# Two decoder layers: mixed attention, state-space heads, cross-attention, routed experts

A Trainium2 kernel in raw Bass, and a series of changes to it. Each change is traced through the code, then its result is given.

Each engine runs its own stream with a loop over DEPTH = 2 layers, and ordering between engines is by explicit semaphores. The sync queue loads weights into a ring of SLOTS = 6 slots, TensorE multiplies into eight PSUM banks, ScalarE and VectorE empty the banks and do norms, softmax and gating, and GpSimd loads parameters and computes the reciprocal roots. Each bank has a pair of counters: bank_full is raised when a job has been written, and bank_read when it has been read; `free`, `full` and `copied` turn a job's place in its bank into the counts to wait for. A layer runs the memory projection, two attention families and state-space heads, then cross-attention, then a routed expert stage in NQ = 8 quads of four experts, with further passes when an expert has more tokens than CAP = 32.

## The inputs

The reference program's inputs, by name, type and shape:

~~~text
x: float32 [1, 256, 1024]
mem: float32 [1, 256, 1024]
norm1_g: float32 [2, 1024]
w_in: float32 [2, 1024, 3084]
fox_fgate_b: float32 [2, 4]
fox_qn_g: float32 [2, 64]
fox_kn_g: float32 [2, 64]
dil_qn_g: float32 [2, 64]
dil_kn_g: float32 [2, 64]
ssd_conv_w: float32 [2, 4, 1024]
ssd_conv_b: float32 [2, 1024]
ssd_dt_bias: float32 [2, 8]
ssd_A_log: float32 [2, 8]
ssd_D: float32 [2, 8]
ssd_norm_g: float32 [2, 512]
w_out: float32 [2, 1024, 1024]
norm2_g: float32 [2, 1024]
mem_norm_g: float32 [2, 1024]
xa_wq: float32 [2, 1024, 1024]
xa_wkv: float32 [2, 1024, 2048]
xa_qn_g: float32 [2, 256]
xa_kn_g: float32 [2, 256]
xa_wo: float32 [2, 1024, 1024]
norm3_g: float32 [2, 1024]
router_wg: float32 [2, 1024, 4]
router_bg: float32 [2, 4]
router_we: float32 [2, 1024, 32]
router_be: float32 [2, 32]
exp_w1: float32 [2, 32, 1024, 512]
exp_w3: float32 [2, 32, 1024, 512]
exp_w2: float32 [2, 32, 512, 1024]
~~~

## The kernel

This version passes the check below. Parts that the changes do not touch are left out, as marked.

~~~python
from contextlib import ExitStack
import concourse.bass as bass
from concourse import mybir
F32 = mybir.dt.float32
I32 = mybir.dt.int32
ALU = mybir.AluOpType
ACT = mybir.ActivationFunctionType
AX = mybir.AxisListType
P = 128
DEPTH, S, D = 2, 256, 1024
NT = S // P
KC = D // P
HD, NH = 64, 4
SH, SP_, SI = 8, 64, 512
XC = 1024
XH, XD = 4, 256
NE, FF = 32, 512
QUAD = 4
CAP = P // QUAD
NQ = NE // QUAD
NG, EPG = 4, 8
EPS = 1e-6
BIG = 1e30
C_FQK, C_FV, C_DQK, C_DV, C_Z, C_XBC, C_DT = 0, 512, 772, 1284, 1540, 2052, 3076
T_FV, T_FF, T_DQK, T_DV, T_Z, T_DT, T_W = 512, 768, 772, 1284, 1540, 2052, 2060
ROWS = {}
# ... lines 27 to 32 left out
ROWS_W = _o
CONST = {}
# ... lines 35 to 39 left out
CONST_W = _o
SLOTS = 6
UNIT = 4096
DENSE = ([("kv", i) for i in range(4)] + [("xbc", 0), ("xbc", 1), ("dt", 0), ("fqk", 0), ("fv", 0), ("dqk", 0),
         ("dv", 0), ("z", 0)] + [("w_out", 0), ("w_out", 1), ("wq", 0), ("wq", 1), ("wo", 0), ("wo", 1)])
DENSE_TURNS = len(DENSE) // SLOTS
assert DENSE_TURNS * SLOTS == len(DENSE)
MOE_UNITS = 12
MOE_TURNS = MOE_UNITS // SLOTS
IN_COLS = {"fqk": (C_FQK, 512), "fv": (C_FV, 260), "dqk": (C_DQK, 512), "dv": (C_DV, 256), "z": (C_Z, 512),
           "dt": (C_DT, 8)}
IN_DEST = {"fqk": 0, "fv": T_FV, "dqk": T_DQK, "dv": T_DV, "z": T_Z, "dt": T_DT}
IN_ORDER = ("dt", "fqk", "fv", "dqk", "dv", "z")
HEADS = [(fam, h) for fam in ("fox", "dil") for h in range(NH)]
L_AHEAD = 2
# ... lines 55 to 87 left out
NB = 8
# ... lines 89 to 101 left out
    return place, uses
PLACE, USES = plan_banks()
LAST_USE = {"kv": lambda i: ("kv", i, 1), "xbc": lambda i: ("xbc", 2 * i + 1), "w_out": lambda i: ("out1", i, 1),
            "wq": lambda i: ("q", i, 1), "wo": lambda i: ("out2", i, 1)}
N_PARAMS = 4 + 3 + len(ROWS) + 2
V_STEPS, A_STEPS, G_STEPS = 128, 2, 12
V_MOE = 4
G_X, G_MEM, G_2, G_3 = 0, 1, 2, 3
def last_use(unit):
    kind, i = unit
    return LAST_USE[kind](i) if kind in LAST_USE else ("in", kind, 1)
def trunk(nc, a, out):
    with ExitStack() as ctx:
        def sb(name, shape, dt=F32):
            return ctx.enter_context(nc.sbuf_tensor(name, shape, dt))
        per_layer = {}
        def sem(name, n=0):
            s = ctx.enter_context(nc.semaphore(name))
            per_layer[s] = n
            return s
        def at(s, l, n):
            return l * per_layer[s] + n
        ring = sb("ring", [P, SLOTS, UNIT])
        X = sb("X", [P, NT, D])
        H = sb("H", [P, NT, KC, P])
        HT = sb("HT", [P, KC, S])
        XBC = sb("XBC", [P, KC, S])
        proj = sb("proj", [P, NT * T_W])
        XBCp = sb("XBCp", [P, KC * (S + 3)])
        XS = sb("XS", [P, NT, SI])
        Y = sb("Y", [P, NT, SI])
        FQ = sb("FQ", [P, NT, 2 * NH, HD + 2])
        FQT = sb("FQT", [P, 2 * NH, S])
        DQT = sb("DQT", [P, 4, S])
        KT = sb("KT", [P, KC, S])
        VM = sb("VM", [P, NT, D])
        SCO = sb("SCO", [P, 2, NT, S])
# ... lines 139 to 151 left out
        DL = sb("DL", [P, NT, 12])
        DTs = sb("DTs", [P, NT, SH])
        CUM = sb("CUM", [P, NT, 12])
# ... lines 155 to 161 left out
        def view(buf, off, *shape):
            n = 1
            for x in shape:
                n *= x
            v = buf[:, off:off + n]
            if len(shape) == 1:
                return v
            names = "abcd"[:len(shape)]
            return v.rearrange(f"p ({' '.join(names)}) -> p {' '.join(names)}", **dict(zip(names, shape)))
        def ring_view(s, w):
            return view(ring[:, s, :], 0, KC, w)
# ... lines 173 to 176 left out
        MN = view(XBCp, 0, NT, KC, P)
        xin = view(XBCp, 0, KC, S + 3)
        MT = XBC[:, :, :]
        mixT = H[:, :, :, :].rearrange("p t c q -> p (t c q)").rearrange("p (c s) -> p c s", c=KC)
        Q_tm = view(proj, 0, NT, D)
        QT = HT[:, :, :]
# ... lines 183 to 197 left out
        CB = view(fqt_flat, 1024, 2, 3 * P)
        Yf = Y[:, :, :].rearrange("p t n -> p (t n)")
        PT = view(Yf, 0, 2, 2 * S)
        junk = (sq, Yf)
        XG = view(proj, 0, KC, P)
        SEL = view(proj, 1024, NT, QUAD, CAP)
        SELG = view(proj, 1280, NT, QUAD, CAP)
        SELT = view(proj, 1536, S)
        HID = view(proj, 1792, 4, P)
        SIGM = view(proj, 2304, FF)
        HIDT = view(proj, 2816, 4, P)
        YS = XS[:, :, :].rearrange("p t n -> p (t n)")
        def c_(name, *shape):
            o, w = CONST[name]
            return view(con, o, *(shape or (w,)))
        def r_(name, *shape):
            o, w = ROWS[name]
            return view(row, o, *(shape or (w,)))
        def bc(ap, *shape):
            return ap.unsqueeze(len(ap.shape)).to_broadcast([P, *shape])
        ident, tri = c_("ident"), c_("tri")
        ones = tri[:, P:2 * P]
        bank = [ctx.enter_context(nc.psum_tensor(f"bank{b}", [P, 512], F32)) for b in range(NB)]
        B_GATH, B_SELT, B_UP, B_HIDT, B_DOWN, B_SCAT = (0, 1), 2, (3, 4), 5, (6, 7), (0, 1, 3, 4)
# ... lines 222 to 254 left out
        decays = sem("decays", SH)
        M_ready = sem("M_ready", SH)
        y_head = sem("y_head", SH - 1)
        z_exp = sem("z_exp", NT)
        Y_ready = sem("Y_ready", NT)
        xmax = sem("xmax", 2 * XH)
        xprobs = sem("xprobs", 2 * XH)
        g_shift, g_exp = sem("g_shift", 1), sem("g_exp", 1)
        e_shift, e_exp = sem("e_shift", 1), sem("e_exp", 1)
        chosen_ready = sem("chosen_ready", 1)
        units_used = sem("units_used")
        sel_ready, selg_ready = sem("sel_ready"), sem("selg_ready")
        gath_full, XG_ready = sem("gath_full"), sem("XG_ready")
        selt_full, SELT_ready = sem("selt_full"), sem("SELT_ready")
        up_exp, hid_ready = sem("up_exp"), sem("hid_ready")
        hidt_full, HIDT_ready = sem("hidt_full"), sem("HIDT_ready")
        YS_ready = sem("YS_ready")
        scat_full = sem("scat_full")
        v_moe = sem("v_moe")
        x_out = sem("x_out")
        def bk(job):
            return bank[PLACE[job][0]]
        def full(job, l):
            b, k = PLACE[job]
            return bank_full[b], at(bank_full[b], l, k + 1)
        def free(job, l):
            b, k = PLACE[job]
            return bank_read[b], at(bank_read[b], l, k + 1)
        def copied(job, l):
            b, k = PLACE[job]
            return bank_read[b], at(bank_read[b], l, k + 2)
        def filled(job):
            return bank_full[PLACE[job][0]]
        def read(job):
            return bank_read[PLACE[job][0]]
        def plain(eng):
            eng.wait_ge(const_in, 16)
        def load_passes(eng, l):
            return eng.value_load(passes_i[0:1, bass.ds(l, 1)], min_val=0, max_val=8 * DEPTH)
        def moe_quads(eng, l, quad, head=None, new_pass=None):
            before = load_passes(eng, l)
            if head:
                head(0, before * NQ)
            with eng.Fori(1 if head else 0, NQ) as q:
                quad(q, before * NQ + q)
            eng.wait_ge(passes_known, at(passes_known, l, 2))
            plain(eng)
            more = eng.snap(load_passes(eng, l + 1) - before)
            with eng.If(more > 1):
                with eng.Fori(1, more) as ps:
                    if new_pass:
                        new_pass()
                    with eng.Fori(0, NQ) as q:
                        quad(q, (before + ps) * NQ + q)
        block = ctx.enter_context(nc.Block())
        @block.sync
        def _(sp):
            sp.dma_start(X[:, :, :], a["x"][0].rearrange("(t p) d -> p t d", p=P)).then_inc(x_in, 16)
            sp.dma_start(con[:, :], a["const"]).then_inc(const_in, 16)
            def dense(kind, i, l):
                name = {"kv": "xa_wkv", "wq": "xa_wq", "w_out": "w_out", "wo": "xa_wo"}.get(kind, "w_in")
                c0, w = IN_COLS.get(kind, (C_XBC if kind == "xbc" else 0, 512))
                rows = "a (c p) n -> p (a c) n" if kind in ("w_out", "wo") else "a (p c) n -> p (a c) n"
                v = a[name][bass.ds(l, 1)].rearrange(rows, c=KC)
                return w, v[:, :, c0 + i * 512:c0 + i * 512 + w]
            with sp.Fori(0, DEPTH) as l:
                sp.wait_ge(passes_known, at(passes_known, l, 1))
                quads_before = sp.snap(load_passes(sp, l) * NQ)
                for n, (kind, i) in enumerate(DENSE):
                    if n < SLOTS:
                        sp.wait_ge(units_used, quads_before * MOE_UNITS + SLOTS + n + 1)
                        plain(sp)
                    else:
                        sp.wait_ge(*full(last_use(DENSE[n - SLOTS]), l))
                    w, src = dense(kind, i, l)
                    sp.dma_start(ring_view(n % SLOTS, w), src).then_inc(landed[n % SLOTS], 16)
                def quad(q, quads, head=False):
                    for n in range(MOE_UNITS):
                        name, i = ("exp_w1", "exp_w3", "exp_w2")[n // 4], n % 4
                        w = a[name][bass.ds(l, 1)].rearrange("a e k n -> (a e) k n")[bass.ds(q * QUAD, QUAD)]
                        if name == "exp_w2":
                            src = w.rearrange("e (p c) n -> p e c n", c=4)[:, :, i, :]
                        else:
                            src = w.rearrange("e (p c) n -> p e (c n)", c=KC)[:, :, i * 1024:(i + 1) * 1024]
                        if head and n < SLOTS:
                            sp.wait_ge(*full(last_use(DENSE[len(DENSE) - SLOTS + n]), l))
                        sp.wait_ge(units_used, quads * MOE_UNITS + SLOTS + n + 1)
                        sp.dma_start(ring[:, n % SLOTS, :].rearrange("p (e n) -> p e n", e=QUAD), src
                                     ).then_inc(landed[n % SLOTS], 16)
                moe_quads(sp, l, quad, head=lambda q, quads: quad(q, quads, head=True))
            sp.wait_ge(vector_layer, DEPTH + 1)
            sp.dma_start(out[0].rearrange("(t p) d -> p t d", p=P), X[:, :, :]).then_inc(x_out, 16)
            sp.wait_ge(x_out, 16)
        @block.gpsimd
        def _(pool):
            pool.wait_ge(const_in, 16)
            with pool.Fori(0, DEPTH) as l:
                steps = [0]
                def rsqrt(ap, n):
                    plain(pool)
                    nc.gpsimd.tensor_scalar(ap, ap, 1.0 / n, EPS, ALU.mult, ALU.add).then_inc(g_step, 1)
                    steps[0] += 1
                    pool.wait_ge(g_step, at(g_step, l, steps[0]))
                    k = ap.free_size()
                    return nc.gpsimd.tensor_tensor(ap, ap, c_("half", 16)[:, 0:k], ALU.pow)
                def load(dst, src, done):
                    pool.dma_start(dst, src).then_inc(done, 16)
                pool.wait_ge(vector_layer, at(vector_layer, l, 1))
                pool.wait_ge(scalar_layer, at(scalar_layer, l, 1))
                plain(pool)
                def layer(name):
                    return a[name][bass.ds(l, 1)]
                load(mem_raw, a["mem"][0].rearrange("(t p) d -> p t d", p=P), mem_in)
                for i, n in enumerate(("norm1_g", "mem_norm_g", "norm2_g", "norm3_g")):
                    load(g_ch[:, i, :], layer(n).rearrange("a (p c) -> p (a c)", c=KC), params_in)
                load(p_rows[0:32, :], layer("ssd_conv_w").rearrange("a k (c p) -> (a k c) p", p=P), params_in)
# ... lines 371 to 375 left out
                load(wr[:, :, NG:], layer("router_we").rearrange("a (p c) n -> p (a c) n", c=KC), params_in)
                pool.wait_ge(mem_ss, at(mem_ss, l, 1))
                rsqrt(ss[:, 0:2], D).then_inc(mem_rs, 1)
                for t in range(NT):
                    pool.wait_ge(k_ss, at(k_ss, l, t + 1))
                    rsqrt(ssk[:, t, :], XD).then_inc(k_rs, 1)
                pool.wait_ge(x_ss, at(x_ss, l, 1))
                rsqrt(ss[:, 2:4], D).then_inc(x_rs, 1)
                for t in range(NT):
                    pool.wait_ge(fd_ss, at(fd_ss, l, t + 1))
                    rsqrt(ssf[:, t, :], HD).then_inc(fd_rs, 1)
                for t in range(NT):
                    pool.wait_ge(y_ss, at(y_ss, l, t + 1))
                    rsqrt(ss[:, 4 + t:5 + t], SI).then_inc(y_rs, 1)
                pool.wait_ge(x_ss, at(x_ss, l, 2))
                rsqrt(ss[:, 2:4], D).then_inc(x_rs, 1)
                for t in range(NT):
                    pool.wait_ge(q_ss, at(q_ss, l, t + 1))
                    rsqrt(ssk[:, t, :], XD).then_inc(q_rs, 1)
                pool.wait_ge(x_ss, at(x_ss, l, 3))
                rsqrt(ss[:, 2:4], D).then_inc(x_rs, 1)
                assert steps[0] == G_STEPS, steps
        @block.scalar
        def _(act):
            act.wait_ge(x_in, 16)
            with act.Fori(0, DEPTH) as l:
                steps = [0]
                def link(ins):
                    steps[0] += 1
                    ins.then_inc(a_step, 1)
                    act.wait_ge(a_step, at(a_step, l, steps[0]))
                def copy_out(job, dst, src):
                    act.wait_ge(*full(job, l))
                    nc.scalar.copy(dst, src).then_inc(read(job), 1)
                def norm_x(k, x_k):
                    if x_k:
                        act.wait_ge(X_ready, at(X_ready, l, x_k))
                    for t in range(NT):
                        last = nc.scalar.activation(junk[t], X[:, t, :], ACT.Square, accum_out=ss[:, 2 + t:3 + t])
                    last.then_inc(x_ss, 1)
                    act.wait_ge(x_rs, at(x_rs, l, k + 1))
                    nc.scalar.activation(H[:, 0], X[:, 0, :].rearrange("p (q c) -> p c q", c=KC), ACT.Copy,
                                         scale=ss[:, 2:3]).then_inc(H_ready, 1)
                act.wait_ge(vector_layer, at(vector_layer, l, 1))
                act.wait_ge(mem_in, at(mem_in, l, 16))
                for t in range(NT):
                    last = nc.scalar.activation(junk[t], mem_raw[:, t, :], ACT.Square, accum_out=ss[:, t:t + 1])
                last.then_inc(mem_ss, 1)
                act.wait_ge(mem_rs, at(mem_rs, l, 1))
                for t in range(NT):
                    last = nc.scalar.activation(MN[:, t], mem_raw[:, t, :].rearrange("p (q c) -> p c q", c=KC),
                                                ACT.Copy, scale=ss[:, t:t + 1])
                last.then_inc(MN_ready, 1)
# ... lines 429 to 432 left out
                        copy_out(("kv", n, t), (K_tm if n < 2 else VM)[:, t, n % 2 * 512:n % 2 * 512 + 512],
                                 bk(("kv", n, t))[:, :])
                for t in range(NT):
                    act.wait_ge(*copied(("kv", 0, t), l))
                    act.wait_ge(*copied(("kv", 1, t), l))
                    for h in range(XH):
                        part = slice(h * XD, (h + 1) * XD)
                        last = nc.scalar.activation(junk[t][:, part], K_tm[:, t, part], ACT.Square,
                                                    accum_out=ssk[:, t, h:h + 1])
                    last.then_inc(k_ss, 1)
                act.wait_ge(k_ss, at(k_ss, l, NT))
                norm_x(0, 0)
                act.wait_ge(pads, at(pads, l, 1))
                for i in range(4):
                    job = ("xbc", i)
                    copy_out(job, xin[:, 2 * i:2 * i + 2, 3:], bk(job)[:, :].rearrange("p (c s) -> p c s", c=2))
                for n in IN_ORDER:
# ... lines 450 to 456 left out
                    if n == "dqk":
                        for t in range(NT):
                            dst = junk[t]
                            act.wait_ge(*copied(("in", "fqk", t), l))
                            act.wait_ge(*copied(("in", "dqk", t), l))
                            nc.scalar.activation(dst[:, 0:512], pt[t][:, 0:512], ACT.Square)
                            nc.scalar.activation(dst[:, 512:1024], pt[t][:, T_DQK:T_DQK + 512], ACT.Square
                                                 ).then_inc(fd_sq, 1)
                def exp_scores(k):
                    for t in range(NT):
                        act.wait_ge(scores, at(scores, l, 2 * k + t + 1))
                        w = (t + 1) * P
                        nc.scalar.activation(SCO[:, k % 2, t, 0:w], SCO[:, k % 2, t, 0:w], ACT.Exp,
                                             bias=smax[:, k % 2, t:t + 1], accum_out=ssum[:, k % 2, t:t + 1]
                                             ).then_inc(exps, 1)
                for t in range(NT):
                    for i in range(2):
# ... lines 474 to 490 left out
                for t in range(NT):
                    act.wait_ge(*copied(("in", "z", t), l))
                    nc.scalar.activation(sq[:, t * SI:(t + 1) * SI], pt[t][:, T_Z:T_Z + SI], ACT.Exp, scale=-1.0
                                         ).then_inc(z_exp, 1)
                for h in range(SH):
                    act.wait_ge(*copied(("L", h), l))
                    nc.scalar.activation(Ls[:, h % 2, :], Ls[:, h % 2, :], ACT.Exp).then_inc(decays, 1)
                norm_x(1, 1)
                for n in range(2):
                    for t in range(NT):
                        copy_out(("q", n, t), Q_tm[:, t, n * 512:(n + 1) * 512], bk(("q", n, t))[:, :])
                for t in range(NT):
                    act.wait_ge(*copied(("q", 0, t), l))
                    act.wait_ge(*copied(("q", 1, t), l))
                    for h in range(XH):
                        part = slice(h * XD, (h + 1) * XD)
                        last = nc.scalar.activation(junk[t][:, part], Q_tm[:, t, part], ACT.Square,
                                                    accum_out=ssk[:, t, h:h + 1])
                    last.then_inc(q_ss, 1)
                def exp_cross(h):
                    for t in range(NT):
                        act.wait_ge(xmax, at(xmax, l, 2 * h + t + 1))
                        nc.scalar.activation(SCO[:, h % 2, t, :], bk(("xs", h, t))[:, 0:S], ACT.Exp,
                                             bias=smax[:, h % 2, t:t + 1], scale=XD ** -0.5,
                                             accum_out=ssum[:, h % 2, t:t + 1]).then_inc(read(("xs", h, t)), 1)
                exp_cross(0)
                for h in range(XH):
                    if h + 1 < XH:
                        exp_cross(h + 1)
                    copy_out(("xpT", h), PT[:, h % 2, :], bk(("xpT", h))[:, :])
                    copy_out(("xo", h), mixT[:, 2 * h:2 * h + 2, :],
# ... lines 522 to 528 left out
                def quad(q, quads):
                    act.wait_ge(selt_full, quads + 1)
                    nc.scalar.copy(SELT, bank[B_SELT][:, 0:S]).then_inc(SELT_ready, 1)
                    act.wait_ge(units_used, quads * MOE_UNITS + MOE_UNITS + 4)
                    nc.scalar.activation(SIGM, bank[B_UP[0]][:, :], ACT.Exp, scale=-1.0).then_inc(up_exp, 1)
                    act.wait_ge(hidt_full, quads + 1)
                    nc.scalar.copy(HIDT, bank[B_HIDT][:, :].rearrange("p (c s) -> p c s", c=4)).then_inc(HIDT_ready, 1)
                    act.wait_ge(units_used, quads * MOE_UNITS + MOE_UNITS + 12)
                    for n in range(2):
                        last = nc.scalar.copy(YS[:, n * 512:(n + 1) * 512], bank[B_DOWN[n]][:, :])
                    last.then_inc(YS_ready, 1)
# ... lines 540 to 542 left out
        def _(dve):
            v = nc.vector
            dve.wait_ge(const_in, 16)
            v.memset(passes[:, :], 0.0)
            v.memset(FQ[:, :, 0:NH, HD:HD + 1], 1.0)
# ... lines 548 to 554 left out
            with dve.Fori(0, DEPTH) as l:
                steps = [0]
                def link(ins):
                    steps[0] += 1
                    ins.then_inc(v_step, 1)
                    dve.wait_ge(v_step, at(v_step, l, steps[0]))
                def gained(job, gain, dst):
                    dve.wait_ge(*full(job, l))
                    v.tensor_tensor(dst, bk(job)[:, :].rearrange("p (c s) -> p c s", c=4), bc(gain, 4, P), ALU.mult
                                    ).then_inc(read(job), 1)
                def copy4(job, dst):
                    dve.wait_ge(*full(job, l))
                    v.tensor_copy(dst, bk(job)[:, :].rearrange("p (c s) -> p c s", c=4)).then_inc(read(job), 1)
                def norm_x(k, gain, name):
                    dve.wait_ge(x_rs, at(x_rs, l, k + 1))
                    v.tensor_scalar(H[:, 1], X[:, 1, :].rearrange("p (q c) -> p c q", c=KC), ss[:, 3:4], None,
                                    ALU.mult).then_inc(H_ready, 1)
                    for t in range(NT):
                        for i in range(2):
                            gained((name, t, i), g_ch[:, gain, 4 * i:4 * i + 4],
                                   HT[:, 4 * i:4 * i + 4, t * P:(t + 1) * P])
                def head_norm(t, tm, gain, rs_sem, done):
                    dve.wait_ge(rs_sem, at(rs_sem, l, t + 1))
                    for h in range(XH):
                        part = tm[:, t, h * XD:(h + 1) * XD]
                        last = v.scalar_tensor_tensor(part, part, ssk[:, t, h:h + 1], r_(gain), ALU.mult, ALU.mult)
                    last.then_inc(done, 1)
                dve.wait_ge(params_in, at(params_in, l, 16 * N_PARAMS))
                dve.wait_ge(*full(("params",), l))
                v.tensor_copy(p_ch[:, :], bk(("params",))[:, 0:44]).then_inc(read(("params",)), 1)
                for t in range(NT):
                    for i in range(2):
                        gained(("memT", t, i), g_ch[:, G_MEM, 4 * i:4 * i + 4],
                               MT[:, 4 * i:4 * i + 4, t * P:(t + 1) * P])
# ... lines 589 to 595 left out
                for t in range(NT):
                    dve.wait_ge(*copied(("in", "dt", t), l))
                    dve.wait_ge(*copied(("in", "fv", t), l))
                    v.tensor_tensor(gate_in[:, t, 0:NH], pt[t][:, T_FF:T_FF + NH], r_("fox_fgate_b"), ALU.add)
                    last = v.tensor_tensor(gate_in[:, t, NH:], pt[t][:, T_DT:T_DT + SH], r_("ssd_dt_bias"), ALU.add)
# ... lines 601 to 619 left out
                v.tensor_scalar(FQ[:, :, NH:, HD], CUM[:, :, 0:NH], -HD ** 0.5, None, ALU.mult
                                ).then_inc(read(job), 1)
                for t in range(NT):
                    dve.wait_ge(fd_rs, at(fd_rs, l, t + 1))
# ... lines 624 to 643 left out
                def mask_scores(k):
                    fam = HEADS[k][0]
                    for t in range(NT):
                        w, job = (t + 1) * P, ("s", HEADS[k], t)
                        if fam == "fox":
                            mask = c_("causal")[:, S - w:S]
                        else:
                            mask = c_("dilated")[:, t * P:t * P + w]
                        dve.wait_ge(*full(job, l))
                        if k >= 2 and t == 0:
                            dve.wait_ge(*full(("pT", HEADS[k - 2]), l))
                        plain(dve)
                        v.tensor_tensor_reduce(out=SCO[:, k % 2, t, 0:w], in0=bk(job)[:, 0:w], in1=mask,
                                               scale=HD ** -0.5, scalar=-BIG, op0=ALU.add, op1=ALU.max,
                                               accum_out=smax[:, k % 2, t:t + 1]).then_inc(read(job), 1)
                        dve.wait_ge(*copied(job, l))
                        v.tensor_scalar(smax[:, k % 2, t:t + 1], smax[:, k % 2, t:t + 1], -1.0, None, ALU.mult
                                        ).then_inc(scores, 1)
                def normalize(k, summed, sem_out, widths):
                    for t in range(NT):
                        dve.wait_ge(*summed(t))
                        link(v.reciprocal(ssum[:, k % 2, t:t + 1], ssum[:, k % 2, t:t + 1]))
                        p = SCO[:, k % 2, t, 0:widths[t]]
                        v.tensor_scalar(p, p, ssum[:, k % 2, t:t + 1], None, ALU.mult).then_inc(sem_out, 1)
                def conv(c):
                    dve.wait_ge(*copied(("xbc", c // 2), l))
                    o = XBC[:, c, :]
                    link(v.tensor_scalar(o, xin[:, c, 0:S], p_ch[:, c:c + 1], p_ch[:, 32 + c:33 + c], ALU.mult,
# ... lines 672 to 677 left out
                def gate(c):
                    dve.wait_ge(sig_exp, at(sig_exp, l, c + 1))
                    s_ = sig[:, c % 2, :]
                    link(v.tensor_scalar(s_, s_, 1.0, None, ALU.add))
                    link(v.reciprocal(s_, s_))
                    v.tensor_tensor(XBC[:, c, :], XBC[:, c, :], s_, ALU.mult).then_inc(conv_gated, 1)
                mask_scores(0)
                for k in range(len(HEADS)):
                    conv(k)
                    if k + 1 < len(HEADS):
                        mask_scores(k + 1)
                    if k:
                        gate(k - 1)
                    normalize(k, lambda t: (exps, at(exps, l, 2 * k + t + 1)), probs, (P, 2 * P))
                gate(KC - 1)
                for g in range(2):
                    job = ("cb", g)
                    dve.wait_ge(*full(job, l))
                    v.tensor_tensor(CB[:, g, :], bk(job)[:, 0:3 * P], tri, ALU.mult).then_inc(read(job), 1)
                for g in range(2):
                    dve.wait_ge(*copied(("cb", g), l))
                def exponents(h):
                    job = ("L", h)
                    if h >= 2:
                        dve.wait_ge(M_ready, at(M_ready, l, h - 1))
                    dve.wait_ge(*full(job, l))
                    v.tensor_scalar(Ls[:, h % 2, 0:S], bk(job)[:, 0:S], CUM[:, 0, NH + h:NH + h + 1], 0.0,
                                    ALU.subtract, ALU.min)
                    v.tensor_scalar(Ls[:, h % 2, S:], bk(job)[:, P:S], CUM[:, 1, NH + h:NH + h + 1], 0.0,
                                    ALU.subtract, ALU.min).then_inc(read(job), 1)
                exponents(0)
                for h in range(SH):
# ... lines 710 to 716 left out
                    v.scalar_tensor_tensor(Ms[:, h % 2, S:], Ls[:, h % 2, S:], DTs[:, 1, h:h + 1],
                                           CB[:, h // 4, S:], ALU.mult, ALU.mult).then_inc(M_ready, 1)
                for t in range(NT):
                    dve.wait_ge(*copied(("xsT", t), l))
                    link(v.tensor_tensor(view(Y[:, t, :], 0, SH, SP_), view(XS[:, t, :], 0, SH, SP_),
                                         bc(r_("ssd_D"), SH, SP_), ALU.mult))
                    dve.wait_ge(*full(("y", t), l))
                    v.tensor_tensor(Y[:, t, :], Y[:, t, :], bk(("y", t))[:, :], ALU.add).then_inc(read(("y", t)), 1)
                    dve.wait_ge(z_exp, at(z_exp, l, t + 1))
                    e = sq[:, t * SI:(t + 1) * SI]
# ... lines 727 to 730 left out
                    v.tensor_tensor_reduce(out=ve[:, :], in0=Y[:, t, :], in1=Y[:, t, :], scale=1.0, scalar=0.0,
                                           op0=ALU.mult, op1=ALU.add, accum_out=ss[:, 4 + t:5 + t]).then_inc(y_ss, 1)
                for t in range(NT):
                    dve.wait_ge(y_rs, at(y_rs, l, t + 1))
                    v.tensor_scalar(Y[:, t, :], Y[:, t, :], ss[:, 4 + t:5 + t], None, ALU.mult).then_inc(Y_ready, 1)
                for t in range(NT):
                    gained(("ysT", t), p_ch[:, 40:44], mixT[:, 4:8, t * P:(t + 1) * P])
                def residual(name, bump):
                    for n in range(2):
                        for t in range(NT):
                            job = (name, n, t)
                            dve.wait_ge(*full(job, l))
                            x = X[:, t, n * 512:(n + 1) * 512]
                            v.tensor_tensor(x, x, bk(job)[:, :], ALU.add).then_inc(read(job), 1)
                    for n in range(2):
                        for t in range(NT):
                            dve.wait_ge(*copied((name, n, t), l))
                    dve.sem_inc(X_ready, 1)
                residual("out1", 1)
# ... lines 750 to 755 left out
                def cross_max(h):
                    for t in range(NT):
                        job = ("xs", h, t)
                        dve.wait_ge(*full(job, l))
                        if h >= 2 and t == 0:
                            dve.wait_ge(*full(("xpT", h - 2), l))
                        m = smax[:, h % 2, t:t + 1]
                        link(v.tensor_reduce(m, bk(job)[:, 0:S], AX.X, ALU.max))
                        v.tensor_scalar(m, m, -XD ** -0.5, None, ALU.mult).then_inc(xmax, 1)
                cross_max(0)
                for h in range(XH):
                    if h + 1 < XH:
                        cross_max(h + 1)
                    normalize(h, lambda t: copied(("xs", h, t), l), xprobs, (S, S))
                residual("out2", 2)
                norm_x(2, G_3, "hT3")
                job = ("router",)
                dve.wait_ge(*full(job, l))
                bias = view(row, ROWS["router_bg"][0], NG + NE).unsqueeze(1).to_broadcast([P, NT, NG + NE])
                link(v.tensor_tensor(lg[:, :, :], bk(job)[:, 0:NT * (NG + NE)].rearrange("p (t n) -> p t n", t=NT),
# ... lines 776 to 822 left out
                def quad(q, quads):
                    n_steps = [0]
                    def step(ins):
                        n_steps[0] += 1
                        ins.then_inc(v_moe, 1)
                        dve.wait_ge(v_moe, quads * V_MOE + n_steps[0])
                    mine = rank[:, :, bass.ds(q * QUAD, QUAD)].unsqueeze(3).to_broadcast([P, NT, QUAD, CAP])
                    places = slot_no[:, :].unsqueeze(1).unsqueeze(1).to_broadcast([P, NT, QUAD, CAP])
                    my_gates = gates[:, :, bass.ds(q * QUAD, QUAD)].unsqueeze(3).to_broadcast([P, NT, QUAD, CAP])
                    v.tensor_tensor(SEL, mine, places, ALU.is_equal).then_inc(sel_ready, 1)
                    dve.wait_ge(sel_ready, quads + 1)
                    v.tensor_tensor(SELG, SEL, my_gates, ALU.mult).then_inc(selg_ready, 1)
                    for i in range(2):
                        dve.wait_ge(gath_full, quads * 2 + i + 1)
                        v.tensor_tensor(XG[:, 4 * i:4 * i + 4, :],
                                        bank[B_GATH[i]][:, :].rearrange("p (c s) -> p c s", c=4),
                                        bc(g_ch[:, G_3, 4 * i:4 * i + 4], 4, P), ALU.mult).then_inc(XG_ready, 1)
                    dve.wait_ge(up_exp, quads + 1)
                    step(v.tensor_scalar(SIGM, SIGM, 1.0, None, ALU.add))
                    step(v.reciprocal(SIGM, SIGM))
                    step(v.tensor_tensor(SIGM, SIGM, bank[B_UP[0]][:, :], ALU.mult))
                    dve.wait_ge(units_used, quads * MOE_UNITS + MOE_UNITS + 8)
                    v.tensor_tensor(HID, SIGM.rearrange("p (q c) -> p c q", c=4),
                                    bank[B_UP[1]][:, :].rearrange("p (q c) -> p c q", c=4), ALU.mult
                                    ).then_inc(hid_ready, 1)
                    for i in range(4):
                        t, n = i // 2, i % 2
                        dve.wait_ge(scat_full, quads * 4 + i + 1)
                        x = X[:, t, n * 512:(n + 1) * 512]
                        last = v.tensor_tensor(x, x, bank[B_SCAT[i]][:, :], ALU.add)
                    step(last)
                    assert n_steps[0] == V_MOE
                def new_pass():
                    v.tensor_scalar(slot_no[:, :], slot_no[:, :], float(CAP), None, ALU.add)
                moe_quads(dve, l, quad, new_pass=new_pass)
                dve.sem_inc(vector_layer, 1)
        @block.tensor
        def _(pe):
            def mm(dst, lhsT, rhs, start=True, stop=True):
                return nc.tensor.matmul(dst, lhsT, rhs, start=start, stop=stop)
            pe.wait_ge(const_in, 16)
            with pe.Fori(0, DEPTH) as l:
                pe.wait_ge(passes_known, at(passes_known, l, 1))
                turn = pe.snap(load_passes(pe, l) * (NQ * MOE_TURNS) + l * DENSE_TURNS)
                pe.wait_ge(vector_layer, at(vector_layer, l, 1))
                def transposes(job, srcs, last_wait=lambda eng: None):
                    pe.wait_ge(*free(job, l))
                    last_wait(pe)
                    for i, src in enumerate(srcs):
                        last = nc.tensor.transpose(bk(job)[0:src.shape[1], i * P:i * P + src.shape[0]], src,
                                                   ident[0:src.shape[0], 0:src.shape[0]])
                    last.then_inc(filled(job), 1)
                def arrived(unit):
                    n = DENSE.index(unit)
                    pe.wait_ge(landed[n % SLOTS], (turn + n // SLOTS + 1) * 16)
                    return ring_view(n % SLOTS, IN_COLS.get(unit[0], (0, 512))[1])
# ... lines 879 to 887 left out
                def all_copied(name):
                    for t in range(NT):
                        for i in range(2):
                            pe.wait_ge(*copied((name, t, i), l))
                def transpose_h(k, name):
                    pe.wait_ge(H_ready, at(H_ready, l, NT * (k + 1)))
                    for t in range(NT):
                        for i in range(2):
                            transposes((name, t, i), [H[:, t, 4 * i + j, :] for j in range(4)])
                    all_copied(name)
                pe.wait_ge(params_in, at(params_in, l, 16 * N_PARAMS))
                transposes(("params",), [p_rows[:, :]], last_wait=plain)
                pe.wait_ge(MN_ready, at(MN_ready, l, 1))
                for t in range(NT):
                    for i in range(2):
                        transposes(("memT", t, i), [MN[:, t, 4 * i + j, :] for j in range(4)])
                all_copied("memT")
                for n in range(4):
# ... lines 906 to 937 left out
                for t in range(NT):
                    pe.wait_ge(*copied(("dT", t), l))
                def score(k):
                    fam, h = HEADS[k]
# ... lines 942 to 951 left out
                for k, (fam, h) in enumerate(HEADS):
                    if k + 1 < len(HEADS):
                        score(k + 1)
                    pe.wait_ge(probs, at(probs, l, 2 * k + 2))
                    transposes(("pT", (fam, h)), [SCO[:, k % 2, 0, 0:P], SCO[:, k % 2, 1, 0:P], SCO[:, k % 2, 1, P:S]])
                    if k % 2:
# ... lines 958 to 974 left out
                def spread(h):
                    job = ("L", h)
                    pe.wait_ge(*free(job, l))
                    d = [DL[:, t, NH + h:NH + h + 1].to_broadcast([P, P]) for t in range(NT)]
                    mm(bk(job)[:, 0:S], d[0], tri[:, 0:S], stop=False)
                    mm(bk(job)[:, P:S], d[1], tri[:, 0:P], start=False).then_inc(filled(job), 1)
# ... lines 981 to 985 left out
                for h in range(SH):
# ... lines 987 to 990 left out
                    M = Ms[:, h % 2, :]
# ... lines 992 to 1058 left out
                def quad(q, quads):
                    turns = (l + 1) * DENSE_TURNS + quads * MOE_TURNS
                    def landed_unit(n):
                        pe.wait_ge(landed[n % SLOTS], (turns + n // SLOTS + 1) * 16)
                        return ring[:, n % SLOTS, :].rearrange("p (e c n) -> p e c n", e=QUAD, n=512)
                    pe.wait_ge(sel_ready, quads + 1)
                    sel = SEL.rearrange("p t e s -> p t (e s)")
                    selg = SELG.rearrange("p t e s -> p t (e s)")
                    for i in range(2):
                        for j in range(4):
                            for t in range(NT):
                                last = mm(bank[B_GATH[i]][:, j * P:(j + 1) * P], H[:, t, 4 * i + j, :], sel[:, t, :],
                                          start=t == 0, stop=t == NT - 1)
                        last.then_inc(gath_full, 1)
                    pe.wait_ge(selg_ready, quads + 1)
                    for t in range(NT):
                        last = nc.tensor.transpose(bank[B_SELT][:, t * P:(t + 1) * P], selg[:, t, :], ident)
                    last.then_inc(selt_full, 1)
                    pe.wait_ge(XG_ready, quads * 2 + 2)
                    for n in range(8):
                        u = landed_unit(n)
                        for c in range(2):
                            k = n % 4 * 2 + c
                            for e in range(QUAD):
                                r = slice(CAP * e, CAP * (e + 1))
                                last = mm(bank[B_UP[n // 4]][r, :], XG[:, k, r], u[:, e, c, :],
                                          start=k == 0, stop=k == KC - 1)
                        last.then_inc(units_used, 1)
                    pe.wait_ge(hid_ready, quads + 1)
                    for j in range(4):
                        last = nc.tensor.transpose(bank[B_HIDT][:, j * P:(j + 1) * P], HID[:, j, :], ident)
                    last.then_inc(hidt_full, 1)
                    pe.wait_ge(HIDT_ready, quads + 1)
                    for n in range(4):
                        u = landed_unit(8 + n)
                        for c in range(2):
                            for e in range(QUAD):
                                r = slice(CAP * e, CAP * (e + 1))
                                last = mm(bank[B_DOWN[c]][r, :], HIDT[:, n, r], u[:, e, c, :],
                                          start=n == 0, stop=n == 3)
                        last.then_inc(units_used, 1)
                    pe.wait_ge(SELT_ready, quads + 1)
                    pe.wait_ge(YS_ready, quads + 1)
                    for i in range(4):
                        t, n = i // 2, i % 2
                        mm(bank[B_SCAT[i]][:, :], SELT[:, t * P:(t + 1) * P], YS[:, n * 512:(n + 1) * 512]
                           ).then_inc(scat_full, 1)
# ... lines 1106 to 1111 left out
    def put(name, v):
        o, w = CONST[name]
        con[:, o:o + w] = v
# ... lines 1115 to 1133 left out
INPUTS = ["x", "mem", "norm1_g", "w_in", "fox_fgate_b", "fox_qn_g", "fox_kn_g", "dil_qn_g", "dil_kn_g",
# ... lines 1135 to 1137 left out
def kernel(**inputs):
# ... lines 1139 to 1144 left out
    aps = {n: nc.dram_tensor(n, v.shape, mybir.dt.from_np(v.dtype), kind="ExternalInput").ap()
           for n, v in arrays.items()}
    out = nc.dram_tensor("out", (1, S, D), F32, kind="ExternalOutput").ap()
# ... lines 1148 to 1151 left out
~~~

## The check

Each version is built for the chip and then run in the instruction-level simulator with its race detector on. The run must end, and the outputs must be finite and agree with the reference within bounds. A version can fail by a data race (a PSUM bank conflict among them), a semaphore race, a deadlock, NaN or inf, wrong values, a read of memory that it has not written, or a refusal by the build. The simulator fills memory that was never written with NaN and refuses most reads of bytes that still belong to an earlier tile.

## Change 1, to the kernel above

~~~diff
--- before.py
+++ after.py
@@ -411,7 +411,7 @@
                     if x_k:
                         act.wait_ge(X_ready, at(X_ready, l, x_k))
                     for t in range(NT):
-                        last = nc.scalar.activation(junk[t], X[:, t, :], ACT.Square, accum_out=ss[:, 2 + t:3 + t])
+                        last = nc.scalar.activation(sq[:, :], X[:, t, :], ACT.Square, accum_out=ss[:, 2 + t:3 + t])
                     last.then_inc(x_ss, 1)
                     act.wait_ge(x_rs, at(x_rs, l, k + 1))
                     nc.scalar.activation(H[:, 0], X[:, 0, :].rearrange("p (q c) -> p c q", c=KC), ACT.Copy,
@@ -419,7 +419,7 @@
                 act.wait_ge(vector_layer, at(vector_layer, l, 1))
                 act.wait_ge(mem_in, at(mem_in, l, 16))
                 for t in range(NT):
-                    last = nc.scalar.activation(junk[t], mem_raw[:, t, :], ACT.Square, accum_out=ss[:, t:t + 1])
+                    last = nc.scalar.activation(sq[:, :], mem_raw[:, t, :], ACT.Square, accum_out=ss[:, t:t + 1])
                 last.then_inc(mem_ss, 1)
                 act.wait_ge(mem_rs, at(mem_rs, l, 1))
                 for t in range(NT):
~~~

The two Square loops, over mem_raw and inside norm_x, now write their discarded squares to sq[:, :] for both values of t instead of to junk[t]. Two things are to be checked: whether the t = 1 activation's write of sq is ordered after the t = 0 activation's write, and whether every earlier access to sq has finished before norm_x writes it.

`junk = (sq, Yf)` gave the two values of t separate destinations. In the mem_raw loop ScalarE now issues two Square activations that both write D = 1024 columns of `sq[:, :]`. No `wait_ge` stands between them: the t = 0 activation carries no increment, and `last.then_inc(mem_ss, 1)` sits on t = 1. The queue is FIFO, but the Trainium skill's ScalarE page measures that back-to-back ACTIVATEs overlap by about 93 ns. Issue order therefore does not show that the first write has ended, and the second write of sq is unordered after it. The loop in norm_x holds the same pair.

Before norm_x(0, 0), `act.wait_ge(k_ss, at(k_ss, l, NT))` asks for 2 increments in layer 0, the second on the last K square, so the squares written earlier have ended there. The mem_raw pair comes before that wait and is met first.

The squares are discarded and the sums go to separate columns of ss, so a chip would lose no value. The race detector refuses the two unordered writes of sq.

Verdict: it fails with a data race.

Result: the version failed with a data race.

~~~text
RaceCondition: Single-core race (core 0)
WRITE(SCO) without proper synchronization with prior op WRITE(SCO) which is Activation instruction #1, but this WRITE is only synchronized with Activation instructions through #0.
Prior Instruction I-694 : ACT Activation wait:S[mem_in]>=R[Activation_tmp_691] out=[dt.float32@SCO_set:[[1024, 128], [1, 1024]], dt.float32@ss_set:[[6, 128], [1, 1]]] in=[dt.float32@FQT_set:[[2048, 128], [1, 1024]], 0, 1, 0] func=ActivationFunctionType.Square 
Current Instruction I-695 : ACT Activation out=[dt.float32@SCO_set:[[1024, 128], [1, 1024]], dt.float32@ss_set+1:[[6, 128], [1, 1]]] in=[dt.float32@FQT_set+1024:[[2048, 128], [1, 1024]], 0, 1, 0] func=ActivationFunctionType.Square  update:S[mem_ss]++1
~~~

## Change 2, to the kernel above

~~~diff
--- before.py
+++ after.py
@@ -287,8 +287,6 @@
             return bank_full[PLACE[job][0]]
         def read(job):
             return bank_read[PLACE[job][0]]
-        def plain(eng):
-            eng.wait_ge(const_in, 16)
         def load_passes(eng, l):
             return eng.value_load(passes_i[0:1, bass.ds(l, 1)], min_val=0, max_val=8 * DEPTH)
         def moe_quads(eng, l, quad, head=None, new_pass=None):
@@ -298,7 +296,6 @@
             with eng.Fori(1 if head else 0, NQ) as q:
                 quad(q, before * NQ + q)
             eng.wait_ge(passes_known, at(passes_known, l, 2))
-            plain(eng)
             more = eng.snap(load_passes(eng, l + 1) - before)
             with eng.If(more > 1):
                 with eng.Fori(1, more) as ps:
@@ -323,7 +320,6 @@
                 for n, (kind, i) in enumerate(DENSE):
                     if n < SLOTS:
                         sp.wait_ge(units_used, quads_before * MOE_UNITS + SLOTS + n + 1)
-                        plain(sp)
                     else:
                         sp.wait_ge(*full(last_use(DENSE[n - SLOTS]), l))
                     w, src = dense(kind, i, l)
@@ -351,7 +347,6 @@
             with pool.Fori(0, DEPTH) as l:
                 steps = [0]
                 def rsqrt(ap, n):
-                    plain(pool)
                     nc.gpsimd.tensor_scalar(ap, ap, 1.0 / n, EPS, ALU.mult, ALU.add).then_inc(g_step, 1)
                     steps[0] += 1
                     pool.wait_ge(g_step, at(g_step, l, steps[0]))
@@ -361,7 +356,6 @@
                     pool.dma_start(dst, src).then_inc(done, 16)
                 pool.wait_ge(vector_layer, at(vector_layer, l, 1))
                 pool.wait_ge(scalar_layer, at(scalar_layer, l, 1))
-                plain(pool)
                 def layer(name):
                     return a[name][bass.ds(l, 1)]
                 load(mem_raw, a["mem"][0].rearrange("(t p) d -> p t d", p=P), mem_in)
@@ -652,7 +646,6 @@
                         dve.wait_ge(*full(job, l))
                         if k >= 2 and t == 0:
                             dve.wait_ge(*full(("pT", HEADS[k - 2]), l))
-                        plain(dve)
                         v.tensor_tensor_reduce(out=SCO[:, k % 2, t, 0:w], in0=bk(job)[:, 0:w], in1=mask,
                                                scale=HD ** -0.5, scalar=-BIG, op0=ALU.add, op1=ALU.max,
                                                accum_out=smax[:, k % 2, t:t + 1]).then_inc(read(job), 1)
@@ -851,7 +844,6 @@
                         x = X[:, t, n * 512:(n + 1) * 512]
                         last = v.tensor_tensor(x, x, bank[B_SCAT[i]][:, :], ALU.add)
                     step(last)
-                    assert n_steps[0] == V_MOE
                 def new_pass():
                     v.tensor_scalar(slot_no[:, :], slot_no[:, :], float(CAP), None, ALU.add)
                 moe_quads(dve, l, quad, new_pass=new_pass)
@@ -865,9 +857,8 @@
                 pe.wait_ge(passes_known, at(passes_known, l, 1))
                 turn = pe.snap(load_passes(pe, l) * (NQ * MOE_TURNS) + l * DENSE_TURNS)
                 pe.wait_ge(vector_layer, at(vector_layer, l, 1))
-                def transposes(job, srcs, last_wait=lambda eng: None):
+                def transposes(job, srcs):
                     pe.wait_ge(*free(job, l))
-                    last_wait(pe)
                     for i, src in enumerate(srcs):
                         last = nc.tensor.transpose(bk(job)[0:src.shape[1], i * P:i * P + src.shape[0]], src,
                                                    ident[0:src.shape[0], 0:src.shape[0]])
@@ -896,7 +887,7 @@
                             transposes((name, t, i), [H[:, t, 4 * i + j, :] for j in range(4)])
                     all_copied(name)
                 pe.wait_ge(params_in, at(params_in, l, 16 * N_PARAMS))
-                transposes(("params",), [p_rows[:, :]], last_wait=plain)
+                transposes(("params",), [p_rows[:, :]])
                 pe.wait_ge(MN_ready, at(MN_ready, l, 1))
                 for t in range(NT):
                     for i in range(2):
~~~

The change deletes plain and all its const_in waits, the last_wait argument of transposes, and the assertion that n_steps equals V_MOE. Two things are to be checked: whether each engine that reads con has waited for const_in before its first such read, and whether the wait now directly before each affected value_load, DMA or engine instruction suffices to hold it.

`sp.dma_start(con[:, :], a["const"]).then_inc(const_in, 16)` stands before the sync queue's layer loop. GpSimd has `pool.wait_ge(const_in, 16)`, VectorE `dve.wait_ge(const_in, 16)` and TensorE `pe.wait_ge(const_in, 16)`, each in front of its `Fori(0, DEPTH)`. The reads of `c_("half", 16)` in rsqrt, of the masks in mask_scores and of ident in transposes lie inside those loops. A second wait for the same 16 adds no event to the first, and no printed ScalarE instruction reads con, so con is covered.

The waits that remain carry the other dependences. moe_quads waits for passes_known before its second value_load, the one behind the deleted plain. The first six dense loads keep units_used, and GpSimd's loads keep vector_layer and scalar_layer. Each rsqrt call follows its own wait, such as mem_ss. mask_scores keeps `full(job, l)` and, from k = 2, the wait for pT. The params transpose keeps params_in and `free(job, l)`.

The default last_wait did nothing. The assertion compared four traced steps with V_MOE = 4 and issued no instruction.

Verdict: it passes the check.

Result: the version passed the check.

## Change 3, on top of change 2

~~~diff
--- before.py
+++ after.py
@@ -105,7 +105,7 @@
             "wq": lambda i: ("q", i, 1), "wo": lambda i: ("out2", i, 1)}
 N_PARAMS = 4 + 3 + len(ROWS) + 2
 V_STEPS, A_STEPS, G_STEPS = 128, 2, 12
-V_MOE = 4
+V_MOE = 5
 G_X, G_MEM, G_2, G_3 = 0, 1, 2, 3
 def last_use(unit):
     kind, i = unit
@@ -258,6 +258,7 @@
         z_exp = sem("z_exp", NT)
         Y_ready = sem("Y_ready", NT)
         xmax = sem("xmax", 2 * XH)
+        xexps = sem("xexps", 2 * XH)
         xprobs = sem("xprobs", 2 * XH)
         g_shift, g_exp = sem("g_shift", 1), sem("g_exp", 1)
         e_shift, e_exp = sem("e_shift", 1), sem("e_exp", 1)
@@ -430,11 +431,9 @@
                     act.wait_ge(*copied(("kv", 0, t), l))
                     act.wait_ge(*copied(("kv", 1, t), l))
                     for h in range(XH):
-                        part = slice(h * XD, (h + 1) * XD)
-                        last = nc.scalar.activation(junk[t][:, part], K_tm[:, t, part], ACT.Square,
+                        last = nc.scalar.activation(junk[t][:, h * XD:(h + 1) * XD], K_tm[:, t, h * XD:(h + 1) * XD], ACT.Square,
                                                     accum_out=ssk[:, t, h:h + 1])
                     last.then_inc(k_ss, 1)
-                act.wait_ge(k_ss, at(k_ss, l, NT))
                 norm_x(0, 0)
                 act.wait_ge(pads, at(pads, l, 1))
                 for i in range(4):
@@ -497,8 +496,7 @@
                     act.wait_ge(*copied(("q", 0, t), l))
                     act.wait_ge(*copied(("q", 1, t), l))
                     for h in range(XH):
-                        part = slice(h * XD, (h + 1) * XD)
-                        last = nc.scalar.activation(junk[t][:, part], Q_tm[:, t, part], ACT.Square,
+                        last = nc.scalar.activation(junk[t][:, h * XD:(h + 1) * XD], Q_tm[:, t, h * XD:(h + 1) * XD], ACT.Square,
                                                     accum_out=ssk[:, t, h:h + 1])
                     last.then_inc(q_ss, 1)
                 def exp_cross(h):
@@ -506,7 +504,7 @@
                         act.wait_ge(xmax, at(xmax, l, 2 * h + t + 1))
                         nc.scalar.activation(SCO[:, h % 2, t, :], bk(("xs", h, t))[:, 0:S], ACT.Exp,
                                              bias=smax[:, h % 2, t:t + 1], scale=XD ** -0.5,
-                                             accum_out=ssum[:, h % 2, t:t + 1]).then_inc(read(("xs", h, t)), 1)
+                                             accum_out=ssum[:, h % 2, t:t + 1]).then_inc(xexps, 1)
                 exp_cross(0)
                 for h in range(XH):
                     if h + 1 < XH:
@@ -573,6 +571,8 @@
                         part = tm[:, t, h * XD:(h + 1) * XD]
                         last = v.scalar_tensor_tensor(part, part, ssk[:, t, h:h + 1], r_(gain), ALU.mult, ALU.mult)
                     last.then_inc(done, 1)
+                def softmax_scale(k, w):
+                    link(v.reciprocal(ssum[:, k % 2, :], ssum[:, k % 2, :]))
                 dve.wait_ge(params_in, at(params_in, l, 16 * N_PARAMS))
                 dve.wait_ge(*full(("params",), l))
                 v.tensor_copy(p_ch[:, :], bk(("params",))[:, 0:44]).then_inc(read(("params",)), 1)
@@ -652,9 +652,9 @@
                         dve.wait_ge(*copied(job, l))
                         v.tensor_scalar(smax[:, k % 2, t:t + 1], smax[:, k % 2, t:t + 1], -1.0, None, ALU.mult
                                         ).then_inc(scores, 1)
-                def normalize(k, summed, sem_out, widths):
-                    for t in range(NT):
-                        dve.wait_ge(*summed(t))
+                def normalize(k, sem_in, sem_out, widths):
+                    for t in range(NT):
+                        dve.wait_ge(sem_in, at(sem_in, l, 2 * k + t + 1))
                         link(v.reciprocal(ssum[:, k % 2, t:t + 1], ssum[:, k % 2, t:t + 1]))
                         p = SCO[:, k % 2, t, 0:widths[t]]
                         v.tensor_scalar(p, p, ssum[:, k % 2, t:t + 1], None, ALU.mult).then_inc(sem_out, 1)
@@ -681,7 +681,7 @@
                         mask_scores(k + 1)
                     if k:
                         gate(k - 1)
-                    normalize(k, lambda t: (exps, at(exps, l, 2 * k + t + 1)), probs, (P, 2 * P))
+                    normalize(k, exps, probs, (P, 2 * P))
                 gate(KC - 1)
                 for g in range(2):
                     job = ("cb", g)
@@ -691,8 +691,6 @@
                     dve.wait_ge(*copied(("cb", g), l))
                 def exponents(h):
                     job = ("L", h)
-                    if h >= 2:
-                        dve.wait_ge(M_ready, at(M_ready, l, h - 1))
                     dve.wait_ge(*full(job, l))
                     v.tensor_scalar(Ls[:, h % 2, 0:S], bk(job)[:, 0:S], CUM[:, 0, NH + h:NH + h + 1], 0.0,
                                     ALU.subtract, ALU.min)
@@ -759,7 +757,7 @@
                 for h in range(XH):
                     if h + 1 < XH:
                         cross_max(h + 1)
-                    normalize(h, lambda t: copied(("xs", h, t), l), xprobs, (S, S))
+                    normalize(h, xexps, xprobs, (S, S))
                 residual("out2", 2)
                 norm_x(2, G_3, "hT3")
                 job = ("router",)
~~~

The change sets V_MOE to 5, moves exp_cross's increment from bank_read to the new xexps, removes ScalarE's wait on k_ss and the M_ready wait in exponents, and adds softmax_scale. Two things are to be checked: whether bank_read of the xs banks still reaches every count that free and copied wait for, and whether v_moe rises by V_MOE in each quad.

Between a job's `free` (k + 1) and its `copied` (k + 2) lies one bank_read increment. exp_cross now raises xexps instead, so the 2 * XH = 8 xs jobs of a layer give none, and later jobs in those banks fall short. A quad calls step four times against V_MOE = 5: at quads = 1 the first step waits for 6 while v_moe is 4 + 1 = 5. exponents also loses its M_ready wait. All three lie behind norm_x(0, 0), whose x_ss leads through x_rs and H_ready to the projections.

Just before that call ScalarE squares K; for t = 0 four activations write `junk[0]`, which is sq, in parts of XD = 256 columns. norm_x then writes all 1024 columns of sq. With x_k = 0 it skips X_ready, and the copied waits for t = 1 cover only the PSUM copies. The t = 1 squares stand between, but no wait for a square's completion does; since back-to-back ACTIVATEs overlap, as the Trainium skill's ScalarE page states, issue order is no proof of completion, and the writes of sq are unordered. These squares are discarded and a chip would lose no value, but the race detector refuses the pair.

Verdict: it fails with a data race.

Result: the version failed with a data race.

~~~text
RaceCondition: Single-core race (core 0)
WRITE(SCO) without proper synchronization with prior op WRITE(SCO) which is Activation instruction #14, but this WRITE is only synchronized with Activation instructions through #9.
Prior Instruction I-722 : ACT Activation wait:S[bank_read7]>=R[Activation_tmp_719] out=[dt.float32@SCO_set:[[1024, 128], [1, 256]], dt.float32@ssk_set:[[8, 128], [1, 1]]] in=[dt.float32@FQT_set:[[2048, 128], [1, 256]], 0, 1, 0] func=ActivationFunctionType.Square 
Current Instruction I-734 : ACT Activation out=[dt.float32@SCO_set:[[1024, 128], [1, 1024]], dt.float32@ss_set+2:[[6, 128], [1, 1]]] in=[dt.float32@X_set:[[2048, 128], [1, 1024]], 0, 1, 0] func=ActivationFunctionType.Square 
~~~

## Change 4, to the kernel above

~~~diff
--- before.py
+++ after.py
@@ -579,6 +579,8 @@
                         part = tm[:, t, h * XD:(h + 1) * XD]
                         last = v.scalar_tensor_tensor(part, part, ssk[:, t, h:h + 1], r_(gain), ALU.mult, ALU.mult)
                     last.then_inc(done, 1)
+                def softmax_scale(k, w):
+                    link(v.reciprocal(ssum[:, k % 2, :], ssum[:, k % 2, :]))
                 dve.wait_ge(params_in, at(params_in, l, 16 * N_PARAMS))
                 dve.wait_ge(*full(("params",), l))
                 v.tensor_copy(p_ch[:, :], bk(("params",))[:, 0:44]).then_inc(read(("params",)), 1)
@@ -652,7 +654,6 @@
                         dve.wait_ge(*full(job, l))
                         if k >= 2 and t == 0:
                             dve.wait_ge(*full(("pT", HEADS[k - 2]), l))
-                        plain(dve)
                         v.tensor_tensor_reduce(out=SCO[:, k % 2, t, 0:w], in0=bk(job)[:, 0:w], in1=mask,
                                                scale=HD ** -0.5, scalar=-BIG, op0=ALU.add, op1=ALU.max,
                                                accum_out=smax[:, k % 2, t:t + 1]).then_inc(read(job), 1)
~~~

The change removes the const_in wait before tensor_tensor_reduce in mask_scores and defines a VectorE helper, softmax_scale. Two things are to be checked: whether VectorE has already waited for const_in before mask_scores reads the causal and dilated masks, and whether defining softmax_scale leaves the v_step count per layer as link and V_STEPS require.

The load of con adds 16 to const_in, and `dve.wait_ge(const_in, 16)` stands near the top of VectorE's stream, before `with dve.Fori(0, DEPTH) as l:`. The Trainium skill's DMA page says the full 16 means that all the data has landed. mask_scores runs inside that loop. Its masks, `c_("causal")[:, S - w:S]` and `c_("dilated")[:, t * P:t * P + w]` with w = 128 or 256, are views of con, so both layers read them after the wait. In front of tensor_tensor_reduce there remain `full(job, l)` for the bank it reads and, for k >= 2 and t = 0, the wait on pT of head k - 2 before the SCO slot is rewritten.

link raises `steps[0]` by one and attaches one v_step increment when it is called. The def of softmax_scale only stores a body that holds a link call. The diff adds no call, and the unchanged lines predate the name, so no reciprocal is issued. normalize keeps its own link per t, and each layer's v_step count stays as it was.

Verdict: it passes the check.

Result: the version passed the check.

## Change 5, to the kernel above

~~~diff
--- before.py
+++ after.py
@@ -323,7 +323,6 @@
                 for n, (kind, i) in enumerate(DENSE):
                     if n < SLOTS:
                         sp.wait_ge(units_used, quads_before * MOE_UNITS + SLOTS + n + 1)
-                        plain(sp)
                     else:
                         sp.wait_ge(*full(last_use(DENSE[n - SLOTS]), l))
                     w, src = dense(kind, i, l)
@@ -351,7 +350,6 @@
             with pool.Fori(0, DEPTH) as l:
                 steps = [0]
                 def rsqrt(ap, n):
-                    plain(pool)
                     nc.gpsimd.tensor_scalar(ap, ap, 1.0 / n, EPS, ALU.mult, ALU.add).then_inc(g_step, 1)
                     steps[0] += 1
                     pool.wait_ge(g_step, at(g_step, l, steps[0]))
~~~

The change removes the const_in waits before the first SLOTS dense weight loads on the sync queue and at the start of rsqrt on GpSimd. Two things are to be checked: whether GpSimd has waited for const_in before rsqrt reads the half constant, and whether the units_used wait alone keeps each of those loads off a ring slot still in use.

GpSimd's stream opens with `pool.wait_ge(const_in, 16)`, before `with pool.Fori(0, DEPTH) as l:`. In rsqrt the tensor_scalar uses immediates; the read of `c_("half", 16)[:, 0:k]` comes in the tensor_tensor behind the g_step wait. Every rsqrt call lies inside the loop, so con has landed, and each call still follows its own wait, such as mem_ss or k_ss.

TensorE raises units_used once per expert unit, 12 per quad, on the last matmul that reads the slot. The printed waits count from an offset of 12: ScalarE asks for `quads * MOE_UNITS + MOE_UNITS + 4` for the fourth unit. A dense load n < 6 waits for quads_before * 12 + 7 + n, which is unit 6 + n of the last quad, the last user of slot (6 + n) % 6 = n. With quads_before = 0 the thresholds are 7 to 12, within the offset. The Trainium skill's TensorE page states that matmuls complete in program order, so the slot's earlier reads have ended too. const_in reports only con, which these loads into ring do not touch.

Verdict: it passes the check.

Result: the version passed the check.
